# A change to a kernel

A Trainium2 kernel in raw Bass. Each change is traced through the code before it is run; then its result is given, and at the end why.

## The inputs

From the reference program:

~~~python
D_MODEL = 1024
BATCH = 1
SEQ = 256
DEPTH = 2
HEAD_DIM = 64
HEADS_PER_GROUP = 8
DILATION_GROUPS = ((128, 1), (512, 4), (2048, 16))
N_GROUPS = len(DILATION_GROUPS)
N_ATTN_HEADS = N_GROUPS * HEADS_PER_GROUP
QKV_WIDTH = N_ATTN_HEADS * HEAD_DIM
ATTN_OUT = HEADS_PER_GROUP * HEAD_DIM
CONV_WIDTH = D_MODEL
CONV_K = 3
D_FF = ((8 * D_MODEL // 3) + 127) // 128 * 128
IN_WIDTH = 3 * QKV_WIDTH + 3 * CONV_WIDTH + 2 * D_MODEL
NUM_BUCKETS = 32
MAX_DISTANCE = 2048
BLOCK = 128
N_SUB = 3
EPS = 1e-6
NEG_INF = -1e30
DEPTH_2 = 1
CHUNK = 64
N_HEADS = 16
N_KV_HEADS = 4
WINDOW = 128
WINDOW_CHUNKS = WINDOW // CHUNK
N_BUCKETS = 32
MAX_DISTANCE_2 = 128
LRU_WIDTH = D_MODEL
LRU_BLOCKS = 16
LRU_BLOCK = LRU_WIDTH // LRU_BLOCKS
CONV_WIDTH_2 = 4
LRU_C = 8.0
D_FF_2 = 2816
RMS_EPS = 1e-6
Q_W = N_HEADS * HEAD_DIM
KV_W = N_KV_HEADS * HEAD_DIM
IN_W = Q_W + 2 * KV_W + 2 * LRU_WIDTH
N_BRANCHES = 2
NEG_INF_2 = -1e30
_drawn_inputs = setup_inputs
def setup_inputs(seed=0):
    out = dict(first_inputs(seed))
    for name, value in second_inputs(seed + 1).items():
        if name != "x":
            out[name + "_2"] = value
    return out
def setup_inputs(seed=0):
    import zlib
    import numpy as np
    out = dict(_drawn_inputs(seed))
    spreads = {}
    factors = {'rg_a_b_2': 4.374, 'attn_sinks_2': 8.0, 'ffn2_post_g_2': 3.552}
    for name, (base, spread) in spreads.items():
        noise = np.random.default_rng([zlib.crc32(name.encode()), seed]).standard_normal(out[name].shape)
        drawn = base * np.exp(spread * noise) if base else spread * noise
        out[name] = __import__('jax').numpy.asarray(drawn.astype(out[name].dtype))
    for name, factor in factors.items():
        out[name] = (out[name] * factor).astype(out[name].dtype)
    return out
~~~

## The kernel

This version passes the check below. Parts that the changes do not touch are left out, as marked.

~~~python
import itertools
import math
from contextlib import ExitStack
import concourse.bass as bass
from concourse import mybir
F32 = mybir.dt.float32
F32R = mybir.dt.float32r
ALU = mybir.AluOpType
ACT = mybir.ActivationFunctionType
AX = mybir.AxisListType.X
P = 128
T = 256
D = 1024
KC = D // P
FF = 2816
UC = 256
NG = FF // UC
DEPTH = 2
HD = 64
# ... lines 20 to 22 left out
ADA_UNITS = 3 * D // UC
STAGES = ("ffn", "mix1", "ffn", "ffn", "mix1", "ffn", "ffn", "mix2", "ffn")
UNITS = {"ffn": 3 * NG, "mix1": 48, "mix2": 34}
# ... lines 26 to 45 left out
def down_unit(i):
    return 3 * i + 4 if i < NG - 1 else 3 * NG - 1
LATE = down_unit(NG - 3)
# ... lines 49 to 55 left out
def is_up(s, k):
    return STAGES[s] == "ffn" and k not in [down_unit(i) for i in range(NG)]
# ... lines 58 to 87 left out
def ffn_ada(s):
    phases = {0: (0, 8, 1, 8), 2: (3, 0, 3, 10), 3: (3, 10, 4, 8)}
    if s not in phases:
        return [None] * NG, [None] * NG
# ... lines 92 to 94 left out
    mid, end = [None] * NG, [None] * NG
    for i in range(1, NG):
# ... lines 97 to 125 left out
    tiles = [(q, u) for q in range(Aq) for u in range(2)] + [(Aq, u) for u in range(t)]
# ... lines 127 to 129 left out
def x_ready(s, t, h, final=False):
    c = 4 * s + (4 if s > 5 else 0)
    if s == 5:
        return c + 4 * t + (2 if final else 0) + h + 1
    return c + 2 * t + h + 1
def build(nc, a, out):
    ctx = ExitStack()
    with ctx:
        def sb(name, shape, dt=F32, where=None):
            return (where or ctx).enter_context(nc.sbuf_tensor(name, shape, dt))
        def sem(name):
            return ctx.enter_context(nc.semaphore(name))
        scr1 = nc.dram_tensor("bias_lines_1", (24, 384), F32, kind="Internal").ap()
        scr2 = nc.dram_tensor("bias_lines_2", (16, 384), F32, kind="Internal").ap()
# ... lines 144 to 148 left out
        x = sb("x", [P, 2, D])
        nn = sb("nn", [P, 2, KC, T], F32R)
        nl, nh = nn[:, 0, :, :], nn[:, 1, :, :]
        acc = sb("acc", [P, 3 * D])
        cH = sb("cH", [P, KC, T], F32R)
        cL = sb("cL", [P, KC, T], F32R)
        gate_b = sb("gate_b", [P, D])
# ... lines 156 to 163 left out
        ident = sb("ident", [P, P])
# ... lines 165 to 177 left out
        def hid(v, i):
            return v[:, 2 * (i % 4):2 * (i % 4) + 2, :]
        with ExitStack() as r:
            B = sb("B", [P, 2, 768], F32, r)
            pT = sb("pT", [P, 768 + 512], F32, r)
            S = sb("S", [P, 2, 768], F32, r)
# ... lines 184 to 220 left out
        with ExitStack() as r:
            xn_a = sb("xn_a", [P, D], F32, r)
            ub_a = sb("ub_a", [P, KC, P], F32, r)
            ada_b = sb("ada_second", [P, 2 * D], F32, r)
            final_b = sb("final_b", [P, D], F32, r)
            sb("pad_b", [P, D], F32, r)
            xn_b = sb("xn_b", [P, D], F32, r)
# ... lines 228 to 230 left out
        S2 = S[:, :, 0:2 * 257]
# ... lines 232 to 234 left out
        def weights_t(s, b0, b1):
            if s % 2 and b0 >= 4:
                return pT_more[:, 768 + (b0 - 4) * P:768 + (b1 - 4) * P]
            return pT[:, s % 2 * 768 + b0 * P:s % 2 * 768 + b1 * P]
        def weights_block(s, b):
            return weights_t(s, b, b + 1)
# ... lines 241 to 251 left out
        def raw_of(n):
            w = raw[:, n % 3, :]
            if n in SWAPPED:
                return w.rearrange("p (m e f) -> p m e f", e=2, f=HD)[:, :, ::-1, :]
            return w
        def paired(n, w):
            return w.rearrange("p (m e f) -> p m e f", e=2, f=HD) if n in SWAPPED else w
# ... lines 259 to 261 left out
        hs = f3[:, :].rearrange("p (t f) -> p t f", t=2)
        sg = f1[:, :].rearrange("p (t f) -> p t f", t=2)
        PA = ctx.enter_context(nc.psum_tensor("PA", [P, 1024], F32))
        PB = ctx.enter_context(nc.psum_tensor("PB", [P, 1024], F32))
        PC = ctx.enter_context(nc.psum_tensor("PC", [P, 2048], F32))
        prod = [PA[:, 0:512], PA[:, 512:1024], PC[:, 1536:2048]]
        both = [PA[:, :], PC[:, 0:1024], PC[:, 1024:2048]]
        MOD = PB[:, 512:528]
        MOD_ROWS = PB[:, 512:1024]
        MOD_COLS = PB[:, 0:512]
        SC = PC[:, 0:1024]
        PT = PB[:, 0:768]
        OB = PC[:, 1024:1280]
        RA = PB[:, 512:1024]
        RX = PC[:, 1536:2048]
        def first_ada(u):
            home = raw[:, u, :] if u < 4 else early[:, (1, 2, 4, 5)[u - 4], :]
            return home.rearrange("p (k f) -> p k f", k=KC)
        gate_hi = oH1[:, :, :].rearrange("p c t -> p (c t)")
        gate_lo = oL1[:, :, :].rearrange("p c t -> p (c t)")
        def pair(i):
            return PB if i % 2 else PA
        def turned(i):
            return pair(i)[:, :].rearrange("p (t x) -> p t x", t=2)[:, :, 0:UC].rearrange("p t (f q) -> p t f q", f=2)
        def by_tile(h):
            return h.rearrange("p f (t q) -> p t f q", t=2)
        raw_full = [sem(f"raw_full{i}") for i in range(4)]
        ada_full2 = sem("ada_full2")
        ada_in = [sem(f"ada_in{i}") for i in range(4)]
        ada_d, ada_p, ada_used = sem("ada_d"), sem("ada_p"), sem("ada_used")
        first_low = sem("first_low")
        hi_done, lo_done, unit_done = sem("hi_done"), sem("lo_done"), sem("unit_done")
        gu0_done, d_done = sem("gu0_done"), sem("d_done")
        sil_done, h32_done, hT_done = sem("sil_done"), sem("h32_done"), sem("hT_done")
        hH_done, hL_done = sem("hH_done"), sem("hL_done")
        x_in, x_done, sq_done, std_done = sem("x_in"), sem("x_done"), sem("sq_done"), sem("std_done")
        xn_done, tn_done, ua_done, ud_done = sem("xn_done"), sem("tn_done"), sem("ua_done"), sem("ud_done")
        nh_done, nl_done = sem("nh_done"), sem("nl_done")
        rs_done = sem("rs_done")
        gc_done = sem("gc_done")
        mod_done, mods_rdy = sem("mod_done"), sem("mods_rdy")
        mod_rowed, mod_copied = sem("mod_rowed"), sem("mod_copied")
        gate_h, gate_l = sem("gate_h"), sem("gate_l")
        gb_full, gate_mm, gate_rdy, fin_full = sem("gb_full"), sem("gate_mm"), sem("gate_rdy"), sem("fin_full")
        v_done, qa_done, qk_done = sem("v_done"), sem("qa_done"), sem("qk_done")
# ... lines 307 to 309 left out
        nm_done, pt_done, av_done = sem("nm_done"), sem("pt_done"), sem("av_done")
# ... lines 311 to 345 left out
        def tail_banks(tail, wide):
            n, out_ = 0, []
            for kind, j in tail:
                if kind == "ya" and wide:
                    out_.append(PC[:, 0:1024])
# ... lines 351 to 355 left out
        def parts(block, s):
            if block == 1:
                h = head1(s)
                return [(q1, g * 4 + h // 2, ((h + (g == 1)) % 2) * HD, k1, g * 4 + h // 2, g * 512 + h * HD)
# ... lines 360 to 362 left out
            return [(q2, hp, e * HD, k2 if kv % 2 == e else k2s, kv // 2, kv * HD)
# ... lines 364 to 371 left out
        def _(sp):
            def load(n, *srcs):
# ... lines 374 to 381 left out
                for g, src in enumerate(srcs):
                    sp.dma_start(dst[:, :, g * w:(g + 1) * w], src).then_inc(raw_full[n % 3], 16)
            def load_ada(unit):
# ... lines 385 to 388 left out
                src = ada_v[p // 3][:, :, (p % 3) * 3 * D + u * UC:(p % 3) * 3 * D + (u + 1) * UC]
                if n in TWICE:
# ... lines 391 to 394 left out
                    sp.dma_start(ada_b, src).then_inc(ada_full2, 16)
# ... lines 396 to 400 left out
                sp.dma_start(raw[:, 3, :].rearrange("p (k f) -> p k f", k=KC), src).then_inc(raw_full[3], 16)
            def ffn(s, g_v, u_v, d_v):
                b = BASE[s]
                mid, end = ffn_ada(s)
                def up(i, kh):
                    rows_, c = slice(4 * kh, 4 * kh + 4), slice(i * UC, (i + 1) * UC)
# ... lines 407 to 413 left out
                for i in range(NG - 2):
# ... lines 415 to 420 left out
                load(b + down_unit(NG - 1), d_v[NG - 1])
                load_ada(mid[NG - 1])
            def tail(s, at, units, srcs, wo, ada):
                for n, (kind, j) in enumerate(units):
                    view, c0, w = srcs[kind]
                    load(BASE[s] + at + n, view[:, :, c0 + j * w:c0 + (j + 1) * w])
# ... lines 427 to 430 left out
            def mixer(s, l):
# ... lines 432 to 437 left out
                for n in range(12):
                    c = n % 2 * QKV + n // 2 * UC
                    load(b + 6 + n, win_v[l][:, :, c:c + UC])
                    if n in MIX_ADA:
                        load_ada(mix_ada(s)[MIX_ADA.index(n) + 1])
                for n in range(12):
                    c = 3 * QKV + n % 3 * D + n // 3 * UC
                    load(b + 18 + n, win_v[l][:, :, c:c + UC])
                    if n + 12 in MIX_ADA:
                        load_ada(mix_ada(s)[MIX_ADA.index(n + 12) + 1])
                tail(s, TAIL_AT1, TAIL1,
                     {"ga": (win_v[l], 3 * QKV + 4 * D, UC), "ya": (wao_v[l], 0, 512),
                      "gc": (win_v[l], 3 * QKV + 3 * D, UC), "yc": (wco_v[l], 0, UC)}, wo_v[l], s + 1)
            for u in range(8):
                sp.dma_start(first_ada(u), ada_v[0][:, :, u * UC:(u + 1) * UC])                    .then_inc(raw_full[u] if u < 4 else ada_in[u - 4], 16)
# ... lines 453 to 457 left out
            for n, c in enumerate([5, 4, 0, 6, 1, 10, 7, 2, 11, 8, 3, 12, 9]):
                load(BASE[7] + n, win2_v[0][:, :, c * UC:(c + 1) * UC])
            load(BASE[7] + 13, wgate2_v[0][:, :, D:D + UC])
            load(BASE[7] + 14, win2_v[0][:, :, 13 * UC:14 * UC])
            tail(7, TAIL_AT2 + 1, TAIL2[1:],
                 {"ga": (wgate2_v[0], D, UC), "ya": (wao2_v[0], 0, UC), "gc": (wgate2_v[0], 0, UC),
                  "yc": (wlru_v[0], 0, UC)}, wo2_v[0], None)
            ffn(8, *[v[0] for v in ffn2_v[1]])
            for t in range(2):
                for h in range(2):
                    sp.wait_ge(x_done, x_ready(8, t, h))
# ... lines 469 to 472 left out
        def _(gp):
            gp.memset(ident[:, :], 0.0).then_inc(const_done, 1)
# ... lines 475 to 482 left out
            gp.affine_select(out=ident[:, :], in_=ident[:, :], compare_op=ALU.not_equal, fill=1.0,
                             base=0, pattern=[[-1, P]], channel_multiplier=1).then_inc(const_done, 1)
            def load_gate(s):
                if s:
                    gp.wait_ge(x_done, x_ready(s - 1, 1, 1))
                if s < 6:
                    l, sub = divmod(s, 3)
                    src = a["ada_b"][l:l + 1, sub * 3 * D + 2 * D:sub * 3 * D + 3 * D]
                else:
                    src = a[("ffn1_post_g_2", "mix_post_g_2", "ffn2_post_g_2")[s - 6]]
                gp.dma_start(gate_b[:, :], src.to_broadcast([P, D])).then_inc(gb_full, 16)
# ... lines 494 to 500 left out
            def load_bias(n, block_, free):
                gp.wait_ge(*free)
                if block_ == 1:
                    src = bass.AP(scr1.tensor, n * 384, [[1, P], [8 * 384, 3], [1, 256]])
                    dst = B[:, n % 2, :].rearrange("p (g n) -> p g n", g=3)
                    gp.dma_start(dst, src).then_inc(b_full[n % 2], 16)
                    return
                src = bass.AP(scr2.tensor, 2 * n * 384, [[1, P], [384, 2], [1, 256]])
                gp.dma_start(B2[:, n % 2, :, 1:257], src).then_inc(b_full[n % 2], 16)
# ... lines 510 to 519 left out
            for l in range(DEPTH):
# ... lines 521 to 524 left out
                if l == DEPTH - 1:
                    gp.dma_start(final_b[:, :], a["final_g"].rearrange("(o d) -> o d", o=1).to_broadcast([P, D]))\
# ... lines 527 to 531 left out
            for g, name in enumerate(("rg_a_w_2", "rg_x_w_2")):
                v = a[name].rearrange("l (c e) i j -> (l e) i c j", e=2)
                for e in range(2):
                    gp.dma_start(wrg[e * HD:(e + 1) * HD, g, :, e * HD:(e + 1) * HD], v[e]).then_inc(wrg_full, 16)
# ... lines 536 to 540 left out
        def _(act):
            A = nc.scalar.activation
            def split(n):
# ... lines 544 to 546 left out
                A(paired(n, parts_of(n)[0]), raw_of(n), ACT.Copy).then_inc(hi_done, 1)
            def after(n):
                act.wait_ge(unit_done, finished(n))
            def ones_wide():
                A(ones_w[:, :], ident[:, :], ACT.Identity, scale=0.0, bias=1.0).then_inc(ones_rdy, 1)
            def gate_high(p):
                act.wait_ge(ada_used, ada_no(p, 11) + 1)
                A(gate_hi, acc[:, 2 * D:3 * D], ACT.Copy).then_inc(gate_h, 1)
            sums = itertools.count(1)
            def row_first(e, source, ready, k):
# ... lines 557 to 560 left out
                A(rowsq[:, E, 2:3], rowsq[:, E, 0:1], ACT.Identity, scale=k / D,
                  bias=eps[:, (0 if k == 1.0 else 1):(1 if k == 1.0 else 2)]).then_inc(sq_done, 1)
                next(sums)
            def row_second(e, source, ready, k):
# ... lines 565 to 568 left out
                A(rowsq[:, E, 3:4], rowsq[:, E, 1:2], ACT.Sqrt, scale=k / D, bias=rowsq[:, E, 2:3])\
# ... lines 570 to 573 left out
            def post_of(s, t):
                return (("p", s, t), lambda h: PC[:, t * D + h * 512:t * D + (h + 1) * 512],
                        lambda h: d_ready(act, s, t, h), 1.0 if s == 7 else 4.0)
            def final_stats(t):
                row_std(("f", 5, t), half_of(t), lambda h: act.wait_ge(x_done, x_ready(5, t, h)), 1.0)
            def next_stats(s, t):
                norm_x(s + 1, t, lambda h: act.wait_ge(x_done, x_ready(s, t, h, True)))
# ... lines 581 to 584 left out
            def apply(Aq, t, between=None):
                ub = norm_tiles(Aq)[1]
                gain, shift = gains(Aq)
                act.wait_ge(tn_done, 4 * Aq + 2 * t + 1)
# ... lines 589 to 592 left out
                def evict(c):
                    return A(ub[:, c, :], PC[:, t * D + c * P:t * D + (c + 1) * P], ACT.Identity,
                             scale=gain[:, c:c + 1], bias=(z8 if shift is None else shift)[:, c:c + 1])
                def high(j):
                    who, count = evicted(Aq, t, j)
                    act.wait_ge(ua_done if who == "act" else ud_done, count)
                    A(nh[:, 2 * j:2 * j + 2, t * P:(t + 1) * P], ub[:, 2 * j:2 * j + 2, :], ACT.Copy)\
# ... lines 600 to 605 left out
                if by_act(Aq, t) == 4:
                    act.wait_ge(tn_done, 4 * Aq + 2 * t + 2)
# ... lines 608 to 618 left out
            def change(s, between, behind):
                Aq = s + 1
                if s < 5:
                    for t in range(2):
                        next_stats(s, t)
                        if t == 0:
                            act.wait_ge(mod_rowed, Aq)
                            A(acc[:, 0:512], MOD_ROWS, ACT.Copy).then_inc(mod_copied, 1)
# ... lines 627 to 662 left out
                        row_std(*post_of(s, t))
            def ffn(s, fo):
                b = BASE[s]
                def silu(i, t):
                    if t:
                        after(b + up_unit(i, 1))
                    else:
                        act.wait_ge(gu0_done, fo * NG + i + 1)
                    if s - 1 in BARE:
                        if i == 0:
                            act.wait_ge(rs_done, 2 * BARE.index(s - 1) + t + 1)
                        E = STAT[("n", s, t)]
                        A(sg[:, t, :], pair(i)[:, t * 512:t * 512 + UC], ACT.Silu, scale=rstd[:, E:E + 1])\
                            .then_inc(sil_done, 1)
                    else:
                        A(sg[:, t, :], pair(i)[:, t * 512:t * 512 + UC], ACT.Silu).then_inc(sil_done, 1)
                def hidden(i):
                    act.wait_ge(hT_done, (fo * NG + i) * 2 + 2)
                    if i > 1:
                        after(b + down_unit(i - 2))
                    A(by_tile(hid(cH, i)), turned(i), ACT.Copy).then_inc(hH_done, 2)
                def hidden_tile(i, t):
                    act.wait_ge(hT_done, (fo * NG + i) * 2 + t + 1)
                    A(by_tile(hid(cH, i))[:, t], turned(i)[:, t], ACT.Copy).then_inc(hH_done, 1)
                if s - 1 not in BARE:
                    split(b + 3)
                silu(0, 0)
                silu(0, 1)
                split(b + 4)
                for i in range(1, NG - 1):
                    split(b + 3 * i + 2)
                    hidden(i - 1)
                    split(b + 3 * i + 3)
                    silu(i, 0)
                    silu(i, 1)
                    split(b + 3 * i + 4)
                    if i == 5 and s < 6:
                        gate_high(s)
                if s == 6:
                    split(b + 32)
                hidden(NG - 2)
                split(b + (33 if s == 6 else 32))
                silu(NG - 1, 0)
                silu(NG - 1, 1)
                A(spare[:, :], eps[:, 0:1], ACT.Sqrt)
                hidden_tile(NG - 1, 0)
                if s < 8:
                    split(b + (34 if s == 6 else 33))
                hidden_tile(NG - 1, 1)
            def weights_out(blk, st0, s):
                nb = len(parts(blk, s)) * width(blk, s) // P
                act.wait_ge(t_done, st0 + s + 1)
                if s >= 2:
                    act.wait_ge(av_done, st0 // 2 + s // 2 if blk == 1 else 16 + s - 1)
                if nb == 6 and s % 2:
                    A(weights_t(s, 4, 6), PT[:, 4 * P:6 * P], ACT.Copy)
                    nb = 4
                A(weights_t(s, 0, nb), PT[:, 0:nb * P], ACT.Copy).then_inc(pt_done, 1)
            def exps(blk, st0, s):
                act.wait_ge(lg_done, st0 + s + 1)
                if blk == 1:
                    L = S[:, s % 2, 0:3 * width(1, s)]
                    A(L, L, ACT.Exp, bias=negm[:, s % 4, 0:1], accum_out=ssum[:, s % 4, 0:1]).then_inc(ex_done, 1)
                else:
                    for e in range(2):
                        i = A(logits2(s)[:, e, :], logits2(s)[:, e, :], ACT.Exp,
                              bias=negm[:, s % 4, e:e + 1], accum_out=ssum[:, s % 4, e:e + 1])
                    i.then_inc(ex_done, 1)
            def chunk_high(n, c, oH):
                act.wait_ge(av_done, 2 * n + 2)
                A(oH[:, c, :], OB, ACT.Copy).then_inc(oh_done, 1)
            def tail(s, at, units, banks, to_gate, gbias, mH, m32, n0, per_chunk):
                b = BASE[s] + at
                for n, (kind, j) in enumerate(units):
                    last = n == len(units) - 1
                    if n == 0:
                        per_chunk()
                    if last:
# ... lines 741 to 754 left out
                    elif kind == "yc":
                        act.wait_ge(m32_done, n0 + j + 1)
                        A(mH[:, 2 * j:2 * j + 2, :].rearrange("p c t -> p (c t)"), m32[:, :], ACT.Copy,
# ... lines 758 to 809 left out
            def mixer(s, l):
                b = BASE[s]
                for n in range(6):
                    after(b + n)
                    if n % 2:
                        for t in range(2):
                            i = A(v1[:, t, n // 2 * 512:(n // 2 + 1) * 512], pair(1 - n // 2 % 2)[:, t * 512:(t + 1) * 512],
                                  ACT.Copy)
                        i.then_inc(v_done, 1)
                    split(b + n + 3)
                for n in range(12):
                    after(b + 6 + n)
                    A((k1 if n % 2 else q1)[:, n // 2 * 2:n // 2 * 2 + 2, :],
                      both[n % 3].rearrange("p (c e t) -> p c e t", c=2, e=2)[:, :, 1, :], ACT.Copy).then_inc(qa_done, 1)
# ... lines 824 to 827 left out
                def conv_high(j):
                    act.wait_ge(c32_done, l * 4 + j + 1)
                    A(cH[:, 2 * j:2 * j + 2, :].rearrange("p c t -> p (c t)"), f3[:, :], ACT.Copy)\
# ... lines 831 to 835 left out
                for j in range(4):
# ... lines 837 to 847 left out
                    A(f1[:, :], prod[0], ACT.Copy).then_inc(cv_act, 1)
# ... lines 849 to 851 left out
                    A(f2[:, :], prod[1], ACT.Copy).then_inc(cv_act, 1)
# ... lines 853 to 887 left out
            A(k2[:, :, :].rearrange("p c t -> p (c t)"), prod[1], ACT.Copy).then_inc(kq_done, 1)
            split(b + 4)
            def queries(j, o):
                A(q2[:, 2 * j:2 * j + 2, :].rearrange("p c t -> p (c t)"), o, ACT.Copy, scale=HD ** -0.5)\
# ... lines 892 to 911 left out
            def lru(j, stage):
# ... lines 913 to 919 left out
                else:
                    act.wait_ge(lru_v, 6 * j + 5)
                    A(cH[:, 2 * j:2 * j + 2, :].rearrange("p c t -> p (c t)"), lw, ACT.Copy).then_inc(cH_done, 1)
# ... lines 923 to 925 left out
            for hu in range(2 * len(SPREAD)):
                c, u = chunk_of(hu), hu // 2 - 1
                j, i = divmod(hu - 2, 6)
                if i == 4 and 0 <= j < 4:
# ... lines 930 to 932 left out
                    A(gl, prod[(1, 0, 1, 0)[j]], ACT.Copy).then_inc(gc_done, 1)
# ... lines 934 to 970 left out
        def _(dve):
            V = nc.vector
            def split(n):
                dve.wait_ge(hi_done, n + 1)
                h, l = parts_of(n)
                V.tensor_tensor(paired(n, l), raw_of(n), paired(n, h.bitcast(F32)), ALU.subtract).then_inc(lo_done, 1)
            def low_part(n, half):
                h, l = parts_of(n)
                c = slice(half * 1024, (half + 1) * 1024)
                dve.wait_ge(hi_done, n + 1)
                i = V.tensor_tensor(l[:, c], raw[:, n % 3, c], h[:, c].bitcast(F32), ALU.subtract)
                if half:
# ... lines 983 to 987 left out
            def gate_low(p):
                dve.wait_ge(gate_h, p + 1)
                V.tensor_tensor(gate_lo, acc[:, 2 * D:3 * D], gate_hi.bitcast(F32), ALU.subtract).then_inc(gate_l, 1)
            def ada_unit(col, w, done):
                o = acc[:, col:col + UC]
# ... lines 993 to 997 left out
            def ada(unit):
# ... lines 999 to 1001 left out
                if n in TWICE:
                    dve.wait_ge(ada_full2, (TWICE.index(n) + 1) * 16)
                    ada_unit(unit[1] * UC, ada_b, ada_used)
                else:
                    dve.wait_ge(raw_full[3], ada_full(n) * 16)
                    ada_unit(unit[1] * UC, raw[:, 3, :].rearrange("p (k f) -> p k f", k=KC), ada_used)
# ... lines 1008 to 1022 left out
            def gates_in(p):
                dve.wait_ge(gate_mm, p + 1)
                dve.wait_ge(gb_full, (p + 1) * 16)
                V.tensor_tensor(gate_b[:, 0:512], PB[:, 0:512], gate_b[:, 0:512], ALU.add)
                V.tensor_tensor(gate_b[:, 512:1024], PB[:, 512:1024], gate_b[:, 512:1024], ALU.add)\
# ... lines 1028 to 1036 left out
            def normed(Aq, t):
                xn = norm_tiles(Aq)[0]
                rs = recip(("n", Aq, t))
                if t:
                    dve.wait_ge(tn_done, 4 * Aq + 2)
                elif Aq == 1:
                    dve.wait_ge(lines_out, 32)
                for h in range(2):
                    V.tensor_scalar(xn[:, h * 512:(h + 1) * 512], x[:, t, h * 512:(h + 1) * 512], rs, None, ALU.mult)\
                        .then_inc(xn_done, 1)
            def apply(Aq, t):
                ub = norm_tiles(Aq)[1]
                gain, shift = gains(Aq)
                dve.wait_ge(tn_done, 4 * Aq + 2 * t + 2)
                for c in range(4, KC):
                    src = PC[:, t * D + c * P:t * D + (c + 1) * P]
                    if shift is None:
                        i = V.tensor_scalar(ub[:, c, :], src, gain[:, c:c + 1], None, ALU.mult)
                    else:
                        i = V.tensor_scalar(ub[:, c, :], src, gain[:, c:c + 1], shift[:, c:c + 1], ALU.mult, ALU.add)
# ... lines 1057 to 1061 left out
            def lows(Aq, t, pairs):
                ub = norm_tiles(Aq)[1]
                for j in pairs:
                    dve.wait_ge(nh_done, Aq * 8 + t * 4 + j + 1)
                    V.tensor_tensor(nl[:, 2 * j:2 * j + 2, t * P:(t + 1) * P], ub[:, 2 * j:2 * j + 2, :],
                                    nh[:, 2 * j:2 * j + 2, t * P:(t + 1) * P].bitcast(F32), ALU.subtract)\
                        .then_inc(nl_done, 1)
            def add_gated(s, t, halves=(0, 1)):
                for h in halves:
# ... lines 1071 to 1073 left out
                    V.tensor_tensor(f1[:, :], PC[:, t * D + h * 512:t * D + (h + 1) * 512],
                                    gate_b[:, h * 512:(h + 1) * 512], ALU.mult)
                    dve.drain()
                    V.scalar_tensor_tensor(xh, f1[:, :], 1.0 if STAGES[s] == "mix1" else 0.5, xh,
                                           ALU.mult, ALU.add).then_inc(x_done, 1)
            def final_norm(t):
# ... lines 1080 to 1082 left out
                for h in range(2):
                    xh = x[:, t, h * 512:(h + 1) * 512]
                    V.scalar_tensor_tensor(xh, xh, rs, final_b[:, h * 512:(h + 1) * 512], ALU.mult, ALU.mult)\
                        .then_inc(x_done, 1)
            def post_gained(s, t):
                if t == 0:
                    dve.wait_ge(gb_full, (s + 1) * 16)
                for h, f in enumerate((f1, f3)):
                    dve.wait_ge(sq_done, squared(s, t, h))
                    V.tensor_tensor(f[:, :], PC[:, t * D + h * 512:t * D + (h + 1) * 512],
                                    gate_b[:, h * 512:(h + 1) * 512], ALU.mult)
            def post_added(s, t, between=None):
                rs = recip(("p", s, t))
                for h, f in enumerate((f1, f3)):
                    xh = x[:, t, h * 512:(h + 1) * 512]
                    V.scalar_tensor_tensor(xh, f[:, :], rs, xh, ALU.mult, ALU.add).then_inc(x_done, 1)
# ... lines 1099 to 1159 left out
                else:
                    early()
                    for t in range(2):
                        add_postnorm(s, t)
                if s < 5 or s == 6:
                    behind()
            def ffn(s, fo, first=None):
                b = BASE[s]
                mid, end = ffn_ada(s)
                def mult(i, t):
                    dve.wait_ge(sil_done, (fo * NG + i) * 2 + t + 1)
                    gate, value = sg[:, t, :], pair(i)[:, t * 512 + UC:(t + 1) * 512]
                    if s - 1 in BARE:
                        E = STAT[("n", s, t)]
                        V.scalar_tensor_tensor(hs[:, t, :], value, rstd[:, E:E + 1], gate, ALU.mult, ALU.mult)\
                            .then_inc(h32_done, 1)
                    else:
                        V.tensor_tensor(hs[:, t, :], value, gate, ALU.mult).then_inc(h32_done, 1)
                def low(i):
                    dve.wait_ge(hH_done, (fo * NG + i) * 2 + 2)
                    V.tensor_tensor(by_tile(hid(cL, i)), turned(i), by_tile(hid(cH, i)).bitcast(F32), ALU.subtract)\
                        .then_inc(hL_done, 2)
                def low_tile(i, t):
                    dve.wait_ge(hH_done, (fo * NG + i) * 2 + t + 1)
                    V.tensor_tensor(by_tile(hid(cL, i))[:, t], turned(i)[:, t], by_tile(hid(cH, i))[:, t].bitcast(F32),
                                    ALU.subtract).then_inc(hL_done, 1)
                if s - 1 not in BARE:
                    split(b + 3)
                mult(0, 0)
                mult(0, 1)
                split(b + 4)
                if first is not None:
                    first()
                for i in range(1, NG - 1):
                    if i > 1 or first is None:
                        ada(mid[i])
                    if i > 1:
                        split(b + 3 * i + 2)
                    low(i - 1)
                    if i == 1:
                        split(b + 3 * i + 2)
                    if i == 1 and first is not None:
                        ada(mid[i])
                    split(b + 3 * i + 3)
                    mult(i, 0)
# ... lines 1205 to 1211 left out
                ada(mid[NG - 1])
                if s == 6:
                    split(b + 32)
                low(NG - 2)
                split(b + (33 if s == 6 else 32))
                mult(NG - 1, 0)
                mult(NG - 1, 1)
                low_tile(NG - 1, 0)
                return lambda: low_tile(NG - 1, 1)
            def logits(blk, st0, s, buse):
                w = width(blk, s)
                h = head1(s) if blk == 1 else s // 2
                dve.wait_ge(sc_done, st0 + s + 1)
                if tile_at(blk, s) == 0 and blk == 1:
                    dve.wait_ge(b_full[h % 2], (buse + h // 2 + 1) * 16)
                elif tile_at(blk, s) == 0:
# ... lines 1228 to 1230 left out
                if blk == 1:
                    L = S[:, s % 2, 0:3 * w].rearrange("p (g n) -> p g n", g=3)
                    b = B[:, h % 2, :].rearrange("p (g n) -> p g n", g=3)
                    V.scalar_tensor_tensor(L, SC[:, 0:768].rearrange("p (g n) -> p g n", g=3)[:, :, 0:w], HD ** -0.5,
# ... lines 1235 to 1237 left out
                    V.reduce_max(negm[:, s % 4, 0:1], S[:, s % 2, 0:3 * w], AX, negate=True).then_inc(lg_done, 1)
# ... lines 1239 to 1244 left out
            def normalise(blk, st0, s):
                w = width(blk, s)
                dve.wait_ge(ex_done, st0 + s + 1)
                if blk == 1:
                    V.reciprocal(rinv[:, 0:1], ssum[:, s % 4, 0:1])
                    dve.drain()
                    L = S[:, s % 2, 0:3 * w]
# ... lines 1252 to 1259 left out
            def chunk_low(n, c, oH, oL):
                dve.wait_ge(oh_done, n + 1)
                V.tensor_tensor(oL[:, c, :], OB, oH[:, c, :].bitcast(F32), ALU.subtract)\
                    .then_inc(ol_done, 1)
            def tail(s, at, units, banks, to_gate, mH, mL, m32, ya, wide, n0, sg0, per_chunk, ada_):
                sgn = sg0
                b = BASE[s] + at
                for n, (kind, j) in enumerate(units):
# ... lines 1268 to 1282 left out
                    else:
# ... lines 1284 to 1291 left out
                        V.scalar_tensor_tensor(mL[:, 2 * j:2 * j + 2, :].rearrange("p c t -> p (c t)"), m32[:, :], 0.5,
                                               mH[:, 2 * j:2 * j + 2, :].rearrange("p c t -> p (c t)").bitcast(F32),
                                               ALU.mult, ALU.subtract).then_inc(mL_done, 1)
# ... lines 1295 to 1299 left out
            for n, u in enumerate((0, 2, 4, 5, 7)):
# ... lines 1301 to 1306 left out
                ada_unit(u * UC, first_ada(u), ada_d)
# ... lines 1308 to 1320 left out
            def small_terms():
                dve.wait_ge(lines_mm, 1)
                for g in range(4):
                    V.tensor_copy(lines[0:(16 if g == 3 else 8), g, :], PC[0:(16 if g == 3 else 8), g * 512:g * 512 + 384])
# ... lines 1325 to 1330 left out
                V.tensor_tensor(lamk[:, 5, :], lamk[:, 1, :], lamk[:, 5, :], ALU.subtract)
# ... lines 1332 to 1342 left out
            def mixer(s, l):
# ... lines 1344 to 1374 left out
                def conv_low(j):
                    dve.wait_ge(cH_done, l * 4 + j + 1)
                    V.tensor_tensor(cL[:, 2 * j:2 * j + 2, :].rearrange("p c t -> p (c t)"), f3[:, :],
                                    cH[:, 2 * j:2 * j + 2, :].rearrange("p c t -> p (c t)").bitcast(F32),
                                    ALU.subtract)
# ... lines 1380 to 1448 left out
            def lru(j, stage):
# ... lines 1450 to 1471 left out
                else:
                    dve.wait_ge(cH_done, 8 + j + 1)
                    V.tensor_tensor(cL[:, 2 * j:2 * j + 2, :].rearrange("p c t -> p (c t)"), lw,
                                    cH[:, 2 * j:2 * j + 2, :].rearrange("p c t -> p (c t)").bitcast(F32),
                                    ALU.subtract).then_inc(lru_v, 1)
# ... lines 1477 to 1528 left out
        def _(pe):
# ... lines 1530 to 1532 left out
            def mm3(o, n, c0, w, xh, xl, first, last):
                wh, wl = parts_of(n)
                MM(o, wh[:, c0:c0 + w], xl, start=first, stop=False, skip_group_check=True)
                MM(o, wl[:, c0:c0 + w], xh, start=False, stop=False, skip_group_check=True)
                return MM(o, wh[:, c0:c0 + w], xh, start=False, stop=last, skip_group_check=True)
            def tok3(o, n, c0, w, xh, xl, first, last):
                wh, wl = parts_of(n)
                MM(o, xl, wh[:, c0:c0 + w], start=first, stop=False, skip_group_check=True)
                MM(o, xh, wl[:, c0:c0 + w], start=False, stop=False, skip_group_check=True)
                return MM(o, xh, wh[:, c0:c0 + w], start=False, stop=last, skip_group_check=True)
# ... lines 1543 to 1546 left out
            def half(n, o, m, xh, xl, nk=KC, cw=UC):
# ... lines 1548 to 1551 left out
            def unit(n, o, xh, xl, nk=KC, cw=UC):
                arrive(n)
                for m in range(cw // P):
                    i = half(n, o, m, xh, xl, nk, cw)
                i.then_inc(unit_done, 1)
            def unit_both(n, o):
                arrive(n)
                wh, wl = parts_of(n)
                for m in range(2):
                    for kk in range(KC):
                        c = slice(kk * UC + m * P, kk * UC + (m + 1) * P)
# ... lines 1563 to 1585 left out
            def mod_rows(p):
                pe.wait_ge(ada_used, ada_no(p, 7) + 1)
                pe.wait_ge(ones_rdy, (p + 1) // 3 + 1)
                for q in range(4):
                    i = MM(MOD_ROWS[32 * q:32 * q + 32, :], ones_w[:, 0:32].bitcast(F32),
                           acc[:, q * 512:(q + 1) * 512], start=True, stop=True, skip_group_check=True)
                i.then_inc(mod_rowed, 1)
            def mod_turn(p):
                pe.wait_ge(mod_copied, p)
                for c in range(4):
                    i = nc.tensor.transpose(MOD_COLS[:, c * P:(c + 1) * P], acc[:, c * P:(c + 1) * P], ident[:, :])
                i.then_inc(mod_done, 1)
            def gate_sums(p):
                pe.wait_ge(gate_l, p + 1)
                pe.wait_ge(ones_rdy, (p + 1) // 3 + 1)
                for h in range(2):
                    o, c = PB[:, h * 512:(h + 1) * 512], slice(h * 512, (h + 1) * 512)
# ... lines 1603 to 1620 stand in the diff
                    n = b + up_unit(i, kh)
                    m = wide(n, pair(i)[:, t * 512:(t + 1) * 512], kh, t, kh == 0, kh == 1, Aq, mid)
                    if t:
                        m.then_inc(unit_done, 1)
                    elif kh:
                        m.then_inc(gu0_done, 1)
                def turn_h(i, t):
                    pe.wait_ge(h32_done, (fo * NG + i) * 2 + t + 1)
# ... lines 1629 to 1634 stand in the diff
                    pe.wait_ge(hL_done, (fo * NG + i) * 2 + (t + 1 if i == NG - 1 else 2))
                    for f in range(2):
                        m = tok3(PC[:, t * D + h * 512:t * D + (h + 1) * 512], n, f * D + h * 512, 512,
                                 tile_of(hid(cH, i), f, t), tile_of(hid(cL, i), f, t), i == 0 and f == 0, i == NG - 1 and f == 1)
                    if (t, h) == (1, 1):
                        m.then_inc(unit_done, 1)
                    elif i == NG - 1:
                        m.then_inc(d_done, 1)
                up(0, 0, 0, s)
                up(0, 1, 0, s, (lambda: turn_x(s, 1)) if s else None)
                up(0, 0, 1, s)
                up(0, 1, 1, s)
                if first is not None:
                    first()
                for i in range(1, NG):
                    if i == 7 and s < 6:
# ... lines 1651 to 1658 stand in the diff
                        if i == 6 and s < 6:
                            pe.wait_ge(hL_done, (fo * NG + i - 1) * 2 + 2)
                            gate_sums(s)
                        if i == 1 and first is not None:
                            pe.wait_ge(lines_sb, 1)
                        for t in range(1 if i == NG - 2 and s != 6 else 2):
                            for h in range(2):
                                down(i - 1, t, h)
                i = NG - 1
                down(i - 1, 0, 0)
                turn_h(i, 0)
                down(i - 1, 0, 1)
                down(i, 0, 0)
                down(i, 0, 1)
                turn_h(i, 1)
                if s < 5:
                    mod_rows(s + 1)
# ... lines 1676 to 1682 left out
                down(i, 1, 1)
                if s == 6:
                    turn_x(s + 1, 0)
            def logits(blk, st0, s):
                w, t, ps = width(blk, s), tile_at(blk, s), parts(blk, s)
                if s >= 1:
                    pe.wait_ge(sc_free, st0 + s)
                for g in SLOTS if blk == 1 else range(2):
                    qt, qc, p0, kt, kc, _ = ps[g]
                    c0 = g * 256 if blk == 1 else g * 512 + 256 - w
                    i = MM(SC[:, c0:c0 + w], qt[p0:p0 + HD, qc, t * P:(t + 1) * P], kt[p0:p0 + HD, kc, 0:w],
                           start=True, stop=True, skip_group_check=True)
                i.then_inc(sc_done, 1)
            def turn_weights(blk, st0, s):
                pe.wait_ge(nm_done, st0 + s + 1)
                if s >= 1:
                    pe.wait_ge(pt_done, st0 + s)
                w = width(blk, s)
                nb = w // P
                for b in range(len(parts(blk, s)) * nb):
                    c0 = b * P if blk == 1 else b // nb * (w + 1) + b % nb * P
                    i = nc.tensor.transpose(PT[:, b * P:(b + 1) * P], S[:, s % 2, c0:c0 + P], ident[:, :])
                i.then_inc(t_done, 1)
            def attend(t, groups, last):
                o = OB[:, t * P:(t + 1) * P]
                for n, blocks in enumerate(zip(*groups)):
                    for e, (v, p) in enumerate(blocks):
                        i = MM(o[e * HD:(e + 1) * HD, :], v, p, start=n == 0, stop=n == last, skip_group_check=True)
                i.then_inc(av_done, 1)
            def attend1(st0, l, pair):
                pe.wait_ge(pt_done, st0 + 2 * pair + 2)
                if pair % 2 == 0 and pair:
                    pe.wait_ge(ol_done, l * 4 + pair // 2)
                nb = 1 + pair % 2
                groups = [[(v1[:, kb, part[5]:part[5] + HD], weights_block(e, g * nb + kb))
                           for g, part in enumerate(parts(1, 2 * pair + e)) for kb in range(nb)] for e in range(2)]
                attend(pair % 2, groups, 3 * nb - 1)
            def attend2(s):
                pe.wait_ge(pt_done, 32 + s + 1)
                if s % 2 == 0 and s:
                    pe.wait_ge(ol_done, 8 + s // 2)
                nb = 1 + s % 2
                groups = [[(v2[:, kb, part[5]:part[5] + HD], weights_block(s, e * nb + kb))
                           for kb in range(nb)] for e, part in enumerate(parts(2, s))]
                attend(s % 2, groups, nb - 1)
            def tail(s, at, units, banks, oH, oL, wide_, first_unit, nka, taken, first_yc=None):
                for n, (kind, j) in enumerate(units):
# ... lines 1730 to 1734 left out
                    elif kind == "ya":
                        pe.wait_ge(ol_done, taken)
                        unit(k, banks[n], oH, oL, nk=nka, cw=512 if wide_ else UC)
                    elif j == 0 and first_yc is not None:
                        first_yc(k, banks[n])
                    else:
                        unit(k, banks[n], cH, cL)
            def out_proj(s, mH, mL, n0):
                b = BASE[s] + UNITS[STAGES[s]] - 4
                def part(j, t):
                    arrive(b + j)
                    pe.wait_ge(mL_done, n0 + j + 1)
                    for h in range(2):
                        for kk in range(2):
                            m = tok3(PC[:, t * D + h * 512:t * D + (h + 1) * 512], b + j, kk * D + h * 512, 512,
# ... lines 1750 to 1769 left out
            MM(PA[:, 512:512 + KC], crow[:, :], ident[0:KC, 0:KC], start=True, stop=True).then_inc(c_turned, 1)
            pe.wait_ge(cs_done, 1)
            def rows_turned():
                pe.wait_ge(in_full, 18 * 16)
                for r in range(3):
                    i = nc.tensor.transpose(PA[:, r * P:(r + 1) * P], rows[:, r, :], ident[:, :])
# ... lines 1776 to 1798 left out
            def bias_lines():
                pe.wait_ge(rel_full, 4 * 16)
                for n, g in enumerate(SLOTS):
                    MM(PC[0:8, n * 512:n * 512 + 384], relt1[:, g * 8:(g + 1) * 8], oneh1[:, g * 384:(g + 1) * 384],
                       start=True, stop=True)
                MM(PC[0:16, 1536:1920], relt2[:, :], oneh2[:, :], start=True, stop=True).then_inc(lines_mm, 1)
            def mixer(s, l):
                b = BASE[s]
                def value(n, t, Aq=None, mid=None):
                    m = wide(b + n, pair(1 - n // 2 % 2)[:, t * 512:(t + 1) * 512], n % 2, t, n % 2 == 0, n % 2 == 1,
# ... lines 1809 to 1829 left out
                for j in range(4):
                    c = b + 18 + 3 * j
                    for u in range(3):
                        arrive(c + u)
                        half(c + u, prod[u], 0, nh, nl)
# ... lines 1835 to 1846 left out
                        half(c + u, prod[u], 1, nh, nl).then_inc(unit_done, 1)
# ... lines 1848 to 1854 left out
                def first_unit(k, o):
                    arrive(k)
                    half(k, o[:, 0:512], 0, nh, nl)
                    turn_weights(1, st0, 15)
                    half(k, o[:, 0:512], 1, nh, nl).then_inc(unit_done, 1)
# ... lines 1860 to 1868 left out
            def values2(t, Aq):
                arrive(b)
                for k in range(KC):
                    need(Aq, t, k)
                    m = tok3(prod[0][:, t * UC:(t + 1) * UC], b, k * UC, UC, tile_of(nh, k, t), tile_of(nl, k, t),
# ... lines 1874 to 1893 left out
            for hu in range(2 * len(SPREAD)):
# ... lines 1895 to 1900 left out
                for kk in range(KC):
                    i = mm3(o[:, m * T:(m + 1) * T], k, kk * UC + m * P, P, nh[:, kk, :], nl[:, kk, :],
# ... lines 1903 to 1933 left out
            def first_recurrent(k, o):
                arrive(k)
                for m in range(2):
                    for kk in range(KC):
                        if m == 0 and kk == 6:
                            pe.wait_ge(lru_v, 6 * 4)
                        i = mm3(o[:, m * T:(m + 1) * T], k, kk * UC + m * P, P, cH[:, kk, :], cL[:, kk, :],
# ... lines 1941 to 1964 left out
def kernel(**inputs):
# ... lines 1966 to 1975 left out
    out = nc.dram_tensor("out_y", (T, D), F32, kind="ExternalOutput").ap()
    build(nc, args, out)
    r = run(nc, [arrays], core_ids=[0])
    return r.results[0]["out_y"].reshape(1, T, D)
~~~

## The check

Each version is built for the chip and then run in the instruction-level simulator with its race detector on. The run must end, and the outputs must be finite and agree with the reference within bounds. A version can fail by a data race, a semaphore race, a deadlock, NaN or inf, wrong values, a read of memory that it has not written, or a refusal by the build. The simulator fills memory that was never written with NaN and refuses most reads of bytes that still belong to an earlier tile.

## Change 1, to the kernel above

~~~diff
--- before.py
+++ after.py
@@ -1603,18 +1603,21 @@
                     MM(o, ones_w[:, :], gate_lo[:, c], start=True, stop=False, skip_group_check=True)
                     i = MM(o, ones_w[:, :], gate_hi[:, c], start=False, stop=True, skip_group_check=True)
                 i.then_inc(gate_mm, 1)
+            def turn_rows(o, tile, e):
+                r = slice(e * HD, (e + 1) * HD)
+                return nc.tensor.transpose(o[:, r], tile[r, :], ident[r, r])
             def turn_x(Aq, t):
                 bare = Aq - 1 in BARE
                 src = x[:, t, :] if bare else norm_tiles(Aq)[0]
-                for h in range(2):
-                    if bare:
-                        pe.wait_ge(x_done, x_ready(Aq - 1, t, h, True))
-                    else:
-                        pe.wait_ge(xn_done, 4 * Aq + 2 * t + h + 1 - (4 if Aq > 6 else 0))
-                    for c in range(4 * h, 4 * h + 4):
-                        i = nc.tensor.transpose(PC[:, t * D + c * P:t * D + (c + 1) * P], src[:, c * P:(c + 1) * P],
-                                                ident[:, :])
-                    i.then_inc(tn_done, 1)
+                if bare:
+                    pe.wait_ge(x_done, x_ready(Aq - 1, t, 1, True))
+                else:
+                    pe.wait_ge(xn_done, 4 * Aq + 2 * t + 2 - (4 if Aq > 6 else 0))
+                for c in range(4):
+                    for e in range(2):
+                        for k, half in ((c, e), (c + 4, 1 - e)):
+                            i = turn_rows(PC[:, t * D + k * P:t * D + (k + 1) * P], src[:, k * P:(k + 1) * P], half)
+                i.then_inc(tn_done, 2)
             def ffn(s, fo, first=None):
                 b = BASE[s]
                 def up(i, kh, t, Aq=None, mid=None):
@@ -1629,6 +1632,13 @@
                     for f in range(2):
                         m = nc.tensor.transpose(turned(i)[:, t, f], hs[:, t, f * P:(f + 1) * P], ident[:, :])
                     m.then_inc(hT_done, 1)
+                def turn_both(i):
+                    pe.wait_ge(h32_done, (fo * NG + i) * 2 + 2)
+                    for f in range(2):
+                        for e in range(2):
+                            for t, half in ((0, e), (1, 1 - e)):
+                                m = turn_rows(turned(i)[:, t, f], hs[:, t, f * P:(f + 1) * P], half)
+                    m.then_inc(hT_done, 2)
                 def down(i, t, h):
                     n = b + down_unit(i)
                     arrive(n)
@@ -1651,8 +1661,7 @@
                         pe.wait_ge(gate_rdy, s + 1)
                     up(i, 0, 0)
                     up(i, 0, 1)
-                    turn_h(i - 1, 0)
-                    turn_h(i - 1, 1)
+                    turn_both(i - 1)
                     up(i, 1, 0)
                     up(i, 1, 1)
                     if i < NG - 1:
~~~

### Trace

1. Hunk by hunk.
- Hunk 1a adds `turn_rows(o, tile, e)`: a transpose of 64 rows (`tile[r, :]`) with `ident[r, r]` into 64 columns `o[:, r]`.
- Hunk 1b alters `turn_x`: one wait instead of one per half, 16 half-height transposes into PC instead of 8 full ones, and one `then_inc(tn_done, 2)` instead of two increments of 1. It touches `x` or the `norm_tiles` tile, `ident`, the two PC banks of token tile t, and `x_done`, `xn_done`, `tn_done`.
- Hunk 2 adds `turn_both(i)`: a wait for `h32_done` at +2, 8 half transposes from `hs` into `turned(i)` in PA or PB, and `hT_done` +2.
- Hunk 3 replaces `turn_h(i - 1, 0)` and `turn_h(i - 1, 1)` by `turn_both(i - 1)`. The `turn_h(i, ·)` calls after the loop stay.

2. Shapes and values of `turn_rows`. HD = 64, so r is 0:64 for e = 0 and 64:128 for e = 1. The input is [64, 128], `ident[r, r]` is [64, 64], and the output is [128, 64]. The product `in.T @ identity` puts rows r of the tile into columns r of the output. The diagonal block 64:128 by 64:128 of `ident` is also an identity, because `affine_select` fills 1 where row equals column. Both operands start at partition 0 or both at 64, so the row tile is the same for each, and the output starts at partition 0. That is the match of start partitions which the Trainium skill's TensorE page asks for. The passing `logits` also contracts over `p0:p0 + HD` with p0 of 0 or 64. The inputs `x` and `ident` are F32 and PSUM is F32.

3. Coverage of `turn_x`. For c = 0: e = 0 gives (k 0, half 0), (k 4, half 1); e = 1 gives (k 0, half 1), (k 4, half 0). For c = 3: (3, 0), (7, 1), (3, 1), (7, 0). Every k from 0 to 7 receives both halves once. `k` and `half` are locals of `turn_x`, so the outer function `half(n, o, ...)` keeps its name in its own scope. No column is left unwritten.

4. Do two row tiles write one bank at the same time? PC columns t*1024 + 0..511 are one bank (A) and +512..1023 the next (B). k = c lies in A, k = c + 4 in B. The issue order per c is: half 0 to A, half 1 to B, half 1 to A, half 0 to B; then for the next c half 0 to A.
- Instructions 1 and 2 use different rows and different banks, so they may overlap.
- Instruction 3 writes A with half 1, while instruction 1 wrote A with half 0. Instruction 3 uses the rows of instruction 2 and must queue behind it. The TensorE page states that matmuls start and end in program order, so instruction 1 ends no later than instruction 2.
- Instruction 4 (half 0, B) starts no earlier than instruction 3, which is behind instruction 2, the previous writer of B.
- Instruction 5 (half 0, A) queues on the rows of instruction 4; instruction 3, the previous writer of A, ends no later than instruction 4.
So each overlapping pair is in separate banks, and any two neighbours on different rows have different banks.

5. Is that order enough for a checker? The PSUM page warns that different row tiles in one bank raise a collision when they are simultaneous. `logits` for block 1 puts g = 0 and g = 1 in the one bank `SC[:, 0:512]` with opposite halves (`(h + (g == 1)) % 2`) and no semaphore between them. The order `SLOTS` is in lines left out. It shows at least that opposite rows in one bank without a semaphore exist in a run that passes. The argument of step 4 does not depend on it; what remains is only how strictly the detector treats such pairs.

6. Reuse of PC in `turn_x`, bare case. The old code waited `x_ready(Aq - 1, t, h, True)` before bank h. The new wait is for h = 1: for s = 5 it is c + 4t + 4. The count is cumulative, so half 0 is included and DVE has read both PC halves before its `x_done` increments. In the other case `4 * Aq + 2 * t + 2 - (4 if Aq > 6 else 0)` equals the old value at h = 1; both halves of xn are then written.

7. `tn_done` counts. Old: +1 after each half, ending 4Aq + 2t + 2. New: +2 at the end, the same total. For Aq = 1, t = 0 the count goes from 4 to 6; ACT's `wait_ge(tn_done, 4 * Aq + 2 * t + 1)` asks for 5 and passes at 6, later but safely. DVE's wait for +2 and `normed`'s `4 * Aq + 2` are each met by such an increment of 2. Does the last instruction cover the half-1 rows too? Program-order completion says that one increment on the last tile's matmul is sound, so the answer is yes.

8. Could the delayed +1 close a cycle? PE now needs x or xn half 1 before ACT sees any increment. DVE's `normed` issues both halves in one loop, with no wait on this tile's transposes between them: the `tn_done` wait stands before the loop and concerns tile 0. `post_added` likewise writes both halves after `recip`. In `add_gated` half 1 depends on the down product, which precedes the transposes. `turn_x(s, 1)` inside `up` already had to wait for h = 1 before PE continued. No producer of half 1 is seen waiting for the first half's transposes; parts of `change` are left out.

9. `turn_both` banks and coverage. `turned(i)` views `pair(i)` as t times 512 columns, first 256 used, as f times 128. t = 0 is the first bank, t = 1 the second. For f = 0 the order is (t0, half 0), (t1, half 1), (t0, half 1), (t1, half 0); f = 1 repeats it at the next 128 columns. All four 128-blocks get both halves. The bank and row alternation is that of step 4, including the seam from f = 0 to f = 1, where both instructions use half 0.

10. Data and reuse for `turn_both`. The wait `(fo * NG + i) * 2 + 2` means both `mult` calls of group i finished, so `hs` is full and the gate and value columns of both banks were read. At i = 0, fo = 0 it is 2; at i = 9, the last call, 20. `hidden(i)` waits `hT_done` for the same +2, and `low(i)` follows `hH_done`. For i = 10, `turn_h` adds 1 per tile and `hidden_tile` waits 21 and 22, so the totals agree. The next write of `hs`, `mult(i + 1, ...)`, still follows `low(i)`, hence `hH_done`, hence `hT_done`.

11. Neighbours on PE. Before `turn_both(i - 1)`, `up(i, 0, 1)` writes `pair(i)`, the other tensor; afterwards `up(i, 1, 0)` does too. The `wide` products around `turn_x` in `ffn` go to PA for i = 0, not PC. Thus a row tile does not share a bank with its full-height neighbours there. With i - 1 transposed in full before `up(i, 1, ...)`, PE waits for `mult(i - 1, 1)`, which the old second call also required at that place.

12. Accumulation state. A starting write clears written-bits over a whole bank, but neither PC's tile nor `pair(i - 1)` has an open sum there: `down` has been consumed by `x_done`, and the `up` sums closed before `silu`. Clearing bits leaves data, so the first half's columns survive the second half's write.

13. Weighing. Counts, coverage, operands and reuse close. The riskiest access is the write of opposite row halves into one bank, closed by the alternation `((c, e), (c + 4, 1 - e))` and `((0, e), (1, 1 - e))` with program-order completion. The residual risk is a bank conflict reported for those pairs. The forecast is that the version will pass.

Verdict before the run: it passes the check (chance of passing: 83 in 100).

### Result

The version failed with a data race.

~~~text
PsumBankConflict: PSUM bank conflict (core 0): PE WRITE(PC) and the earlier PE WRITE(PC) both use PSUM bank 4, partitions 0-31, and nothing orders them: the earlier instruction is PE instruction #43 and engine PE is only synchronized with PE instructions through #20. PSUM collision: two Tensor Engine matmuls from different row tiles (stationary operands at SBUF partitions 0 and 64, tiling mode 64x128) write the same PSUM bank quadrant (partitions 0-127 and 0-127) without ordering. The PE array runs different row tiles of one tiling mode concurrently; on trn2 this is NRT error 1004 (PSUM_COLLISION) at 4 or more fp32 columns per matmul and silently wrong sums at 1-2 columns.
Prior Instruction I-7518 :  PE Matmult wait:S[xn_done]>=2 out=[dt.float32@PC_set:[[2048, 128], [1, 64]]] in=[dt.float32@ident_set:[[128, 64], [1, 64]], dt.float32@xn_b_set:[[1024, 64], [1, 128]]] start_tensor_calc=True stop_tensor_calc=True is_transpose=True tile_size=(64, 128) tile_position=(0, 0) 
Current Instruction I-7520 :  PE Matmult out=[dt.float32@PC_set+64:[[2048, 128], [1, 64]]] in=[dt.float32@ident_set+8256:[[128, 64], [1, 64]], dt.float32@xn_b_set+65536:[[1024, 64], [1, 128]]] start_tensor_calc=True stop_tensor_calc=True is_transpose=True tile_size=(64, 128) tile_position=(64, 0) 
~~~

## Trying a fix

Instructions I-7518 and I-7520 are the first and third transposes of `turn_x`: `ident` offset 8256 is 64 * 128 + 64, so the second has e = 1, and PC column 64 is still block 0. Row tiles 0 and 64 thus write PSUM bank 4 with no wait between. `for k, half in ((c, e), (c + 4, 1 - e)):` inside the c loop set this off. Step 4 treats queueing behind the same rows as completion; back-to-back matmuls overlap, so ordered ends do not separate them. `turn_both` has the same slip in PA and PB. A repair can give each bank one row tile until a semaphore shows those writes complete, then swap the tiles. With e outermost, one PE wait per call suffices. A partial `tn_done` or `hT_done` would release readers early, so this wait takes a separate semaphore.

~~~diff
--- before.py
+++ after.py
@@ -299,4 +299,5 @@
         nh_done, nl_done = sem("nh_done"), sem("nl_done")
         rs_done = sem("rs_done")
+        row_tiles_done = sem("row_tiles_done")
         gc_done = sem("gc_done")
         mod_done, mods_rdy = sem("mod_done"), sem("mods_rdy")
@@ -1607,4 +1608,8 @@
                 r = slice(e * HD, (e + 1) * HD)
                 return nc.tensor.transpose(o[:, r], tile[r, :], ident[r, r])
+            row_tile_turns = itertools.count(1)
+            def swap_rows(i):
+                i.then_inc(row_tiles_done, 1)
+                pe.wait_ge(row_tiles_done, next(row_tile_turns))
             def turn_x(Aq, t):
                 bare = Aq - 1 in BARE
@@ -1614,8 +1619,10 @@
                 else:
                     pe.wait_ge(xn_done, 4 * Aq + 2 * t + 2 - (4 if Aq > 6 else 0))
-                for c in range(4):
-                    for e in range(2):
+                for e in range(2):
+                    for c in range(4):
                         for k, half in ((c, e), (c + 4, 1 - e)):
                             i = turn_rows(PC[:, t * D + k * P:t * D + (k + 1) * P], src[:, k * P:(k + 1) * P], half)
+                    if e == 0:
+                        swap_rows(i)
                 i.then_inc(tn_done, 2)
             def ffn(s, fo, first=None):
@@ -1635,8 +1642,10 @@
                 def turn_both(i):
                     pe.wait_ge(h32_done, (fo * NG + i) * 2 + 2)
-                    for f in range(2):
-                        for e in range(2):
+                    for e in range(2):
+                        for f in range(2):
                             for t, half in ((0, e), (1, 1 - e)):
                                 m = turn_rows(turned(i)[:, t, f], hs[:, t, f * P:(f + 1) * P], half)
+                        if e == 0:
+                            swap_rows(m)
                     m.then_inc(hT_done, 2)
                 def down(i, t, h):
~~~

Before the swap each bank receives one row tile only; the wait for the last transpose of that half also covers its predecessors, since PE completes in order. The new semaphore is raised and awaited by PE alone, one count per call, so it cannot cycle. `tn_done` and `hT_done` keep their totals. Remaining risks are a semaphore limit and an unordered row tile in left-out lines; ordinary data waits separate the printed reuses of these banks, so passing is likely. Chance of passing: 88 in 100.

The patched version passed the check.

The run confirms that the new loop order, together with the wait at the row-tile swap, closes the conflict in the simulator; the patched version was not run on a chip. It cures the fault and keeps the half-height transposes in `turn_x` and `turn_both`. It gives up overlap across the swap: PE drains the first set of halves before the second starts. The hunk in `turn_both` was not tested alone, and the message names only `turn_x`. The reason given for a separate semaphore holds for `tn_done`, on which ACT's `apply` waits for `4 * Aq + 2 * t + 1`. It does not hold for `hT_done`: `hidden(i)` waits for +2 and `hidden_tile` serves only the last group, so a count of 1 at the swap in `turn_both` would have released no printed reader early.

## Why change 1 failed

The Trainium skill's PSUM page decides the case: different row tiles may not write one bank × quadrant at the same time, and software must synchronize them. Before the change each transpose here spanned all 128 rows, so no two of these transposes were different row tiles.

Chip: unclear. The page reports an error for overlapping row tiles, but matmuls also start and complete in program order, and this version was not run on a chip.

The trace in hindsight. Step 4 failed at "So each overlapping pair is in separate banks", drawn from "Instruction 3 uses the rows of instruction 2 and must queue behind it." It put an inferred chain of queue order in place of the synchronization that software owes. `then_inc(tn_done, 2)` comes only after all 16 transposes, and no wait lies between them, so the printed loop already showed two row tiles in one bank with no semaphore between them. Step 9 reused that chain for `turn_both`, and step 13 ranked the right access but closed it by the same chain.

Step 5 likely read slot as group. In `bias_lines`, `enumerate(SLOTS)` puts group g in slot n, so the `(g == 1)` in `parts` need not mean slot 1, and `SC[:, 0:512]` need not hold opposite halves. Its claim that opposite rows in one bank occur in a passing run was unproved; likely the slot order keeps equal halves together, though the value of `SLOTS` is not printed.

To carry over. When matmuls or transposes use fewer than all 128 rows, list for each PSUM bank × quadrant the row tile and tiling mode of every write, and require a wait, direct or through another engine, or an explicit drain between writes from different row tiles of one tiling mode, or a bank for each; alternating banks in program order did not satisfy the check here.
